# A change to a kernel

A Trainium2 kernel in raw Bass. Each change is traced through the code before it is run; then its result is given, and at the end why.

## The inputs

From the reference program:

~~~python
D_MODEL = 1024
BATCH = 1
SEQ = 512
DEPTH = 1
CHUNK = 64
N_META = 16
LN_EPS = 1e-5
RMS_EPS = 1e-6
HG_HEADS = 8
HG_DK = 128
HG_DV = D_MODEL // HG_HEADS
HG_K_WIDTH = HG_HEADS * HG_DK
HG_V_WIDTH = HG_HEADS * HG_DV
LRU_WIDTH = D_MODEL
LRU_BLOCKS = 8
LRU_BLOCK = LRU_WIDTH // LRU_BLOCKS
CONV_W = 4
LRU_C = 8.0
SPLIT_SIZES = (HG_K_WIDTH, HG_K_WIDTH, HG_V_WIDTH, HG_V_WIDTH, LRU_WIDTH, LRU_WIDTH, D_MODEL, D_MODEL)
IN_COLS = 2 * HG_K_WIDTH + 2 * HG_V_WIDTH + 2 * LRU_WIDTH + 2 * D_MODEL
N_EXPERTS = 64
TOP_K = 6
D_EXPERT = 256
D_SHARED = 256
ROUTED_SCALE = 2.5
EXPERT_BLOCK = 128
DEEPNORM_ALPHA = (2.0 * DEPTH) ** 0.25
DEEPNORM_BETA = (8.0 * DEPTH) ** -0.25
kernel_name = 'hybrid_hgrn2_rglru_moe_block'
~~~

The reference program's inputs, by name, type and shape:

~~~text
x: float32 [1, 512, 1024]
meta_tokens: float32 [16, 1024]
ln_in_g: float32 [1024]
ln_in_b: float32 [1024]
w_in: float32 [1, 1024, 8192]
b_in: float32 [1, 8192]
hg_lb_logits: float32 [2, 1024]
hg_norm_g: float32 [1, 128]
conv_w: float32 [1, 4, 1024]
conv_b: float32 [1, 1024]
lru_wa: float32 [1, 8, 128, 128]
lru_ba: float32 [1, 1024]
lru_wx: float32 [1, 8, 128, 128]
lru_bx: float32 [1, 1024]
lru_lambda: float32 [1, 1024]
w_out: float32 [1, 1024, 1024]
ln1_g: float32 [1, 1024]
ln1_b: float32 [1, 1024]
router_w: float32 [1, 1024, 64]
router_bias: float32 [1, 64]
we_gate: float32 [1, 64, 1024, 256]
we_up: float32 [1, 64, 1024, 256]
we_down: float32 [1, 64, 256, 1024]
ws_gate: float32 [1, 1024, 256]
ws_up: float32 [1, 1024, 256]
ws_down: float32 [1, 256, 1024]
ln2_g: float32 [1, 1024]
ln2_b: float32 [1, 1024]
~~~

## The kernel

This version passes the check below. Parts that the changes do not touch are left out, as marked.

~~~python
from contextlib import ExitStack
import numpy as np
import concourse.bass as bass
from concourse import mybir
P = 128
D = 1024
KB = D // P
META = 16
T = 512
TA = META + T
TT = T // P
HEADS = 8
GROUPS = 8
GQ, GF, GV, GO, GX, GL, GHG, GLRU = range(8)
PAIRS = GROUPS // 2
PARTS = 4
W_ORDER = (GF, GV, GQ, GX, GO, GL, GHG, GLRU)
EARLY = 2
CHUNK = 64
# ... lines 20 to 29 left out
QUAD = 4
QUADS_MAX = ITEMS // QUAD
CHUNK_W = 2048
CHUNKS = 3
PAIR = 2
RING = CHUNKS * QUAD
TAB = 5
MERGED_CHUNK = 4
FAR = 4096.0
ALPHA = 2.0 ** 0.25
LN_EPS, RMS_EPS = 1e-5, 1e-6
# ... lines 41 to 52 left out
class Steps:
    def __init__(self, eng, sem, base=0):
        self.eng, self.sem, self.base, self.n = eng, sem, base, 0
    def __call__(self, ins):
        self.n += 1
        ins.then_inc(self.sem, 1)
        self.eng.wait_ge(self.sem, self.base + self.n)
    def add(self, ins):
        self.n += 1
        ins.then_inc(self.sem, 1)
    def sync(self):
        self.eng.wait_ge(self.sem, self.base + self.n)
def program(nc, a, out, stop=9, dbg=None):
    with ExitStack() as whole:
        sems = {}
        def sem(name):
            if name not in sems:
                sems[name] = whole.enter_context(nc.semaphore(name))
            return sems[name]
        top = [(nc.sbuf_base + 63) // 64 * 64]
        def sb(name, shape, dt=F32, at=None):
            size = int(np.prod(shape[1:])) * (2 if dt == BF16 else 4)
            if at is None:
                at = top[0]
                top[0] += (size + 63) // 64 * 64
                assert top[0] <= nc.sbuf_usable_end, (name, top[0])
            return nc.alloc_sbuf_tensor_at(name, shape, dt, offset=at)
        pair = [whole.enter_context(nc.psum_tensor(f"pair{i}", [P, 1024], F32)) for i in range(4)]
        banks = [pair[i // 2][:, (i % 2) * 512:(i % 2) * 512 + 512] for i in range(8)]
        mem = {}
        mem["ident"] = sb("ident", [P, P])
        mem["ones"] = sb("ones", [P, P])
        mem["acc"] = sb("acc", [P, TT, D])
        raw_at = top[0]
# ... lines 87 to 95 left out
        mem["h1_rows"] = nc.dram_tensor("h1_rows", (T, D), F32, kind="Internal").ap()
        mem["w_raw"] = sb("w_raw", [P, PAIRS, 2, D])
        after_w = top[0]
        front(nc, a, sem, sb, banks, mem, stop, dbg, top, raw_at, ring_end, phase, after_w)
        if stop <= 2:
            return
        top[0] = after_w
        out_and_route(nc, a, sem, sb, banks, pair, mem, stop, dbg, top, phase)
        if stop <= 3:
            return
        top[0] = phase
        experts(nc, a, sem, sb, banks, pair, mem, stop, dbg)
        if stop <= 4:
            dump(nc, sem, dbg, mem["acc"][:, :, :])
            return
        top[0] = phase
        output_norm(nc, a, sem, sb, mem, out)
def project_out(pe, mem, banks, t, n, j):
    return pe.matmul(banks[2 * (t % 2) + n][:, :], mem["merged"][:, j, t * P:(t + 1) * P],
                     mem["w_raw"][:, j // 2, j % 2, n * 512:(n + 1) * 512], start=(j == 0), stop=(j == HEADS - 1))
def front(nc, a, sem, sb, banks, mem, stop, dbg, top, raw_at, ring_end, phase, after_w):
    ident, ones, acc, merged, w_raw = (mem[n] for n in ("ident", "ones", "acc", "merged", "w_raw"))
    low, low_end = [raw_at], raw_at + MERGED_CHUNK * CHUNK_W * 4
    def sb_low(name, shape):
        at = low[0]
        low[0] += int(np.prod(shape[1:])) * 4
        assert low[0] <= low_end
        return sb(name, shape, at=at)
    top[0] = raw_at + (MERGED_CHUNK + 2) * CHUNK_W * 4
    hT = [sb(f"hT{n}", [P, KB, TA], F32R) for n in range(2)]
    par = [sb(f"par{s}", [P, NCOL]) for s in range(2)]
    lw = [sb(f"lw{s}", [P, 2, P]) for s in range(2)]
    cols = sb("cols", [P, 2, KB])
    cmask = sb("cmask", [P, CHUNK])
    mid, mid_end = [top[0]], phase
    def sb_mid(name, shape):
        at = mid[0]
        mid[0] += (int(np.prod(shape[1:])) * 4 + 63) // 64 * 64
        assert mid[0] <= mid_end, (name, mid, mid_end)
        return sb(name, shape, at=at)
    assert top[0] <= ring_end
# ... lines 137 to 144 stand in the diff
    def load_pair(sp, j, m):
        sp.dma_start(w_raw[:, m], a["w_in"][j, :, m]).then_inc(sem(f"w_here_{m}"), 16)
    def split_hi(act, j, n):
# ... lines 148 to 259 stand in the diff
        b = sb_low("b", [P, TA])
        q = sb_low("q", [P, T])
        eq = sb_low("eq", [P, T])
# ... lines 263 to 269 stand in the diff
        vt = sb("vt", [P, TT, P])
        vm = sb_mid("vm", [META, P])
        sc = sb_low("sc", [P, TT, CHUNK])
        S = sb_low("S", [P, NCH, P])
        vT = sb("vT", [P, TA])
        o2 = vT[:, 0:T]
        rms = sb("rms", [P, T])
        y = sb("y", [P, T])
        xr = sb_mid("xr", [P, CONV_W - 1 + TA])
        xc = sb_mid("xc", [P, TA])
        rr = sb_mid("rr", [P, TA])
        ii = sb_mid("ii", [P, TA])
        la = sb_mid("la", [P, TA])
        pp = sb_mid("pp", [P, TA])
        u = sb_mid("u", [P, TA])
# ... lines 285 to 291 stand in the diff
        split_at = (slice(0, TA // 2), slice(TA // 2, TA))
        wide = {GF: (BF_, BQ_), GV: (BV_, BX_), GX: (BX_, BF_)}
        halves = lambda t: t[:, :].rearrange("p (t h s) -> p t h s", t=TT, h=2)
        of_half = lambda bank: bank[:, 0:TT * CHUNK].rearrange("p (t s) -> p t s", t=TT)
        chunked = lambda t: t.rearrange("p (c s) -> p c s", c=NCH)
# ... lines 297 to 305 stand in the diff
                        sp.wait_ge(sem("w_lo_ready"), GROUPS * (j - 1) + 6 + 2 * m)
                        sp.wait_ge(sem("all_cols_here"), 16)
                    load_pair(sp, j, m)
                    if m == 0 and params:
                        load_params(sp, j, s)
            load_head(1, 1)
            with sp.Fori(1, HEADS // 2) as r:
# ... lines 313 to 320 stand in the diff
                for s in range(2):
                    j = 2 * r + s
                    def project(g, bank=None):
                        n = W_ORDER.index(g)
                        to = [(wide[g][i][:, 0:TA // 2], split_at[i]) for i in range(2)] if bank is None else \
# ... lines 326 to 331 stand in the diff
                                                     start=(k == 0 and m == 0), stop=(k == KB - 1 and m == 2))
                        return last
                    pe.wait_ge(sem("hg_taken"), j + 1)
                    pe.wait_ge(sem("l_taken"), j + 1)
                    project(GF).then_inc(pe_sem["f_done"], 1)
                    pe.wait_ge(sem("o_taken"), j + 1)
                    pe.wait_ge(sem("lru_taken"), j + 1)
                    project(GV).then_inc(pe_sem["v_done"], 1)
                    pe.wait_ge(sem("f_taken"), j + 1)
                    project(GQ, BQ_).then_inc(pe_sem["q_done"], 1)
                    pe.wait_ge(sem("v_taken"), j + 1)
                    pe.wait_ge(sem("ri_taken"), j + 1)
                    for t in range(TT):
                        pe.transpose(BV_[:, t * P:(t + 1) * P], vT[:, META + t * P:META + (t + 1) * P], ident[:])
                    pe.transpose(B7[0:META, 128:256], vT[:, 0:META], ident[:]).then_inc(pe_sem["vt_done"], 1)
                    project(GX).then_inc(pe_sem["x_done"], 1)
                    pe.wait_ge(sem("vt_taken"), j + 1)
                    project(GO, BV_).then_inc(pe_sem["o_done"], 1)
                    pe.wait_ge(sem("q_taken"), j + 1)
                    project(GL, BQ_).then_inc(pe_sem["l_done"], 1)
# ... lines 352 to 354 left out
                    pe.transpose(B7[0:META, 256:384], k_st[:, 0:META], ident[:]).then_inc(pe_sem["kt_done"], 1)
# ... lines 356 to 362 left out
                    last.then_inc(pe_sem["ri_done"], 1)
# ... lines 364 to 371 left out
                    last.then_inc(pe_sem["sc_done"], 1)
# ... lines 373 to 378 left out
                    last.then_inc(pe_sem["kv_done"], 1)
                    pe.wait_ge(sem("x_taken"), j + 1)
                    project(GHG, BF_).then_inc(pe_sem["hg_done"], 1)
# ... lines 382 to 391 left out
                    last.then_inc(pe_sem["out_done"], 1)
                    project(GLRU, BX_).then_inc(pe_sem["lru_done"], 1)
                    pe.wait_ge(sem("o2_ready"), j + 1)
                    pe.matmul(B5[:, 0:T], ones[:], o2, start=True, stop=True).then_inc(pe_sem["rms_done"], 1)
            for name in ("o_taken", "l_taken", "hg_taken", "lru_taken"):
                pe.wait_ge(sem(name), HEADS + 1)
            for j in range(HEADS):
                if j % 2 == 0:
                    pe.wait_ge(sem(f"w_here_{j // 2}"), 16 * (HEADS + 1))
                if j == HEADS - 1:
                    pe.wait_ge(sem("merged_done"), HEADS)
                for t in range(EARLY):
                    for n in range(2):
                        last = project_out(pe, mem, banks, t, n, j)
# ... lines 406 to 415 stand in the diff
                    c = lambda n: par[s][:, n:n + 1]
                    act.wait_ge(sem(f"par_here_{s}"), 16 * r + 16)
                    act.wait_ge(pe_sem["f_done"], j + 1)
                    for of, bank in zip(split_at, wide[GF]):
                        last = act.activation(sig_f[:, of], bank[:, 0:TA // 2], ACT.Sigmoid, bias=c(C_BF))
                    last.then_inc(sem("f_taken"), 1)
                    split_hi(act, j, 4)
                    act.wait_ge(sem("f_ready"), j + 1)
                    act.activation(u[:], f[:], ACT.Ln).then_inc(sem("lf_ready"), 1)
                    act.wait_ge(pe_sem["v_done"], j + 1)
                    for of, bank in zip(split_at, wide[GV]):
                        last = act.activation(vT[:, of], bank[:, 0:TA // 2], ACT.Identity, bias=c(C_BV))
                    last.then_inc(sem("v_taken"), 1)
                    split_hi(act, j, 5)
                    act.wait_ge(pe_sem["q_done"], j + 1)
                    act.activation(q_in[:], BQ_[:, 0:T], ACT.Sigmoid, bias=c(C_BQ)).then_inc(sem("sigq_ready"), 1)
                    split_hi(act, j, 6)
                    act.wait_ge(pe_sem["vt_done"], j + 1)
                    act.activation(vm[:], B7[0:META, 128:256], ACT.Copy)
                    act.activation(vt[:].rearrange("p t c -> p (t c)"), BV_[:, 0:T], ACT.Copy).then_inc(sem("vt_taken"), 1)
# ... lines 436 to 444 left out
                    act.wait_ge(pe_sem["x_done"], j + 1)
# ... lines 446 to 449 left out
                    act.wait_ge(pe_sem["o_done"], j + 1)
                    act.activation(sg[0][:], BV_[:, 0:T], ACT.Sigmoid, bias=c(C_BG)).then_inc(sem("sigo_ready"), 1)
                    split_hi(act, j + 1, 0)
                    act.wait_ge(pe_sem["l_done"], j + 1)
                    act.activation(gx[:], BQ_[:, 0:T], ACT.Identity, bias=c(C_BL)).then_inc(sem("l_taken"), 1)
                    act.wait_ge(pe_sem["kt_done"], j + 1)
                    act.activation(kTm[:], B7[0:META, 256:384], ACT.Copy)
                    act.activation(kT[:].rearrange("p t c -> p (t c)"), B4[:, 0:T], ACT.Copy).then_inc(sem("kt_taken"), 1)
                    split_hi(act, j + 1, 1)
                    act.wait_ge(pe_sem["ri_done"], j + 1)
                    act.activation(rr[:, 0:META], B7[:, 32:48], ACT.Sigmoid, bias=c(C_BA))
                    act.activation(rr[:, META:TA], B5[:, 0:T], ACT.Sigmoid, bias=c(C_BA))
                    act.activation(ii[:, 0:META], B7[:, 48:64], ACT.Sigmoid, bias=c(C_BI))
                    act.activation(ii[:, META:TA], B6[:, 0:T], ACT.Sigmoid, bias=c(C_BI)).then_inc(sem("ri_taken"), 1)
                    act.wait_ge(sem("ri_taken"), j + 2)
                    act.wait_ge(sem("gelu_arg"), j + 1)
                    act.activation(gt[:], gt[:], ACT.Sigmoid, scale=GELU_B).then_inc(sem("gelu_sig"), 1)
                    act.activation(la[:], rr[:], ACT.Exp, scale=own[s][:, 2:3])
                    act.activation(pp[:], rr[:], ACT.Tanh, scale=own[s][:, 3:4]).then_inc(sem("a_ready"), 1)
                    act.wait_ge(pe_sem["hg_done"], j + 1)
                    act.activation(sg[1][:], BF_[:, 0:T], ACT.Sigmoid, bias=c(C_BHG)).then_inc(sem("hg_taken"), 1)
                    split_hi(act, j + 1, 2)
                    act.wait_ge(pe_sem["out_done"], j + 1)
                    act.activation(halves(o2)[:, :, 0], of_half(B4), ACT.Square)
                    act.activation(halves(o2)[:, :, 1], of_half(B6), ACT.Square).then_inc(sem("o2_ready"), 1)
                    act.wait_ge(pe_sem["lru_done"], j + 1)
                    act.activation(sg[2][:], BX_[:, 0:T], ACT.Sigmoid, bias=c(C_BLRU)).then_inc(sem("lru_taken"), 1)
                    split_hi(act, j + 1, 3)
                    act.wait_ge(sem("u2_ready"), j + 1)
                    act.activation(pp[:], pp[:], ACT.Sqrt, scale=2.0).then_inc(sem("u_root"), 1)
                    act.wait_ge(pe_sem["rms_done"], j + 1)
                    act.activation(rms[:], B5[:, 0:T], ACT.Sqrt, bias=eps[:], scale=1.0 / P).then_inc(sem("rms_ready"), 1)
        @block.vector
# ... lines 483 to 488 stand in the diff
            v.wait_ge(sem("all_cols_here"), 16)
            st0(v.tensor_scalar(lam[:, 5], all_cols[:, 0], -1.0, None, ALU.mult))
            st0.add(v.tensor_scalar(lam[:, 2], lam[:, 5], 0.0, None, ALU.max))
# ... lines 492 to 497 stand in the diff
            st0(v.tensor_scalar(t_, e_, 2.0, None, ALU.add))
            st0(v.reciprocal(t_, t_))
            st0(v.tensor_tensor(t_, t_, e_, ALU.mult))
            st0(v.tensor_tensor(s2, t_, t_, ALU.mult))
            st0(v.tensor_scalar(ac, s2, 2.0 / 15, 2.0 / 13, ALU.mult, ALU.add))
            for n in (11, 9, 7, 5, 3, 1):
                st0(v.tensor_tensor(ac, ac, s2, ALU.mult))
                st0(v.tensor_scalar(ac, ac, 2.0 / n, None, ALU.add))
            st0(v.tensor_tensor(ac, ac, t_, ALU.mult))
# ... lines 507 to 515 stand in the diff
                    st = Steps(v, sem("dve2_step"), N * j + st0.n)
                    c = lambda n: par[s][:, n:n + 1]
                    v.wait_ge(sem(f"par_here_{s}"), 16 * r + 16)
                    st(v.tensor_copy(own[s][:], derived[:, bass.ds(j, 1)].rearrange("p a n -> p (a n)")))
                    v.wait_ge(sem("f_taken"), j + 1)
                    st(v.tensor_scalar(f[:], sig_f[:], own[s][:, 1:2], own[s][:, 0:1], ALU.mult, ALU.add))
                    v.tensor_scalar(kk[:], f[:], -1.0, 1.0, ALU.mult, ALU.add).then_inc(sem("f_ready"), 1)
                    v.wait_ge(sem("lf_ready"), j + 1)
                    st(v.tensor_tensor_scan(b[:], reset[:], u[:], 0.0, ALU.mult, ALU.add))
                    b4 = b[:, META:TA].rearrange("p (c i s) -> p c i s", c=NCH, i=NSUB)
                    mid = b4[:, :, :, SUB // 2 - 1:SUB // 2]
                    bc = chunked(b[:, META:TA])
                    st.add(v.tensor_tensor(chunked(k_st[:, META:TA]), bc[:, :, CHUNK - 1:CHUNK].broadcast_to([P, NCH, CHUNK]),
                                           bc, ALU.subtract))
                    v.tensor_tensor(k_st[:, 0:META], b[:, META - 1:META].broadcast_to([P, META]), b[:, 0:META],
                                    ALU.subtract).then_inc(sem("kst_arg"), 1)
                    for i in range(NSUB):
                        n = SUB * (i + 1)
                        st.add(v.tensor_tensor(k_in[:, i, :, 0:n], mid[:, :, i].broadcast_to([P, NCH, n]),
                                               bc[:, :, 0:n], ALU.subtract))
                    v.tensor_tensor(eq[:].rearrange("p (c i s) -> p (c i) s", c=NCH, i=NSUB),
                                    b4.rearrange("p c i s -> p (c i) s"),
                                    mid.rearrange("p c i s -> p (c i) s").broadcast_to([P, NCH * NSUB, SUB]),
                                    ALU.subtract).then_inc(sem("args_ready"), 1)
# ... lines 540 to 569 left out
                    v.wait_ge(pe_sem["sc_done"], j + 1)
# ... lines 571 to 573 left out
                    v.wait_ge(pe_sem["kv_done"], j + 1)
# ... lines 575 to 586 left out
                    st(v.reciprocal(u[:], u[:]))
# ... lines 588 to 593 left out
                    st(v.tensor_tensor(gx[:], gx[:], pp[:, META:TA], ALU.mult))
                    v.wait_ge(sem("lru_taken"), j + 2)
                    st(v.tensor_tensor(gx[:], gx[:], sg[2][:], ALU.mult))
                    v.wait_ge(sem("rms_ready"), j + 1)
                    st(v.reciprocal(y[:], rms[:]))
                    for h, bank in enumerate((B4, B6)):
                        st(v.scalar_tensor_tensor(halves(y)[:, :, h], of_half(bank), c(C_NG), halves(y)[:, :, h],
                                                  ALU.mult, ALU.mult))
                    v.wait_ge(sem("o_taken"), j + 2)
# ... lines 603 to 619 stand in the diff
                for n in range(PARTS):
                    split_lo(pool, j + 1, n)
    if stop <= 2:
        dump(nc, sem, dbg, merged[:, :, :])
def load_chunk(sp, a, raw, sem, slot, expert, c):
    src = a["w_gate_up"][expert, :, c] if c < 2 else a["w_down"][expert]
# ... lines 626 to 628 left out
def out_and_route(nc, a, sem, sb, banks, pair, mem, stop, dbg, top, phase):
    ident, ones, acc, merged, raw = (mem[n] for n in ("ident", "ones", "acc", "merged", "raw"))
    h1_rows = mem["h1_rows"]
    g1 = sb("g1", [P, D])
    b1 = sb("b1", [P, D])
    h1T = sb("h1T", [P, KB, T])
    rw = sb("rw", [P, KB, E])
    rbias = sb("rbias", [P, E])
    ws_gu = sb("ws_gu", [P, KB, 2 * F])
    ws_dn = sb("ws_dn", [P, 2, D])
    stats = sb("stats1", [P, TT, 2, 6])
    mv = sb("mv1", [P, TT, 2])
    rs = sb("rs1", [P, TT, 2])
    before = sb("before", [P, P])
# ... lines 643 to 649 left out
    with nc.Block() as block:
        @block.sync
        def _(sp):
            sp.dma_start(g1[:], a["norm_rows"][2:3].broadcast_to([P, D])).then_inc(sem("ln1_here"), 16)
            sp.dma_start(b1[:], a["norm_rows"][3:4].broadcast_to([P, D])).then_inc(sem("ln1_here"), 16)
            for t, n in ((rw, "router_w"), (rbias, "router_bias"), (before, "before"), (before2, "before2"),
                         (steps64, "steps64"), (steps4, "steps4"), (e_col, "e_col"), (iota, "iota"),
                         (onehot, "onehot"), (tok, "tok")):
                src = a[n].broadcast_to([P, E]) if n == "router_bias" else a[n]
                sp.dma_start(t[:], src).then_inc(sem("route_here"), 16)
            sp.dma_start(ws_gu[:], a["ws_gate_up"]).then_inc(sem("shared_here"), 16)
            sp.dma_start(ws_dn[:], a["ws_down"]).then_inc(sem("shared_here"), 16)
            for t in range(TT):
                for c in range(CHUNKS):
                    if ring_slot(t, c) not in (MERGED_CHUNK, MERGED_CHUNK + 1):
                        load_chunk(sp, a, raw, sem, ring_slot(t, c), t, c)
            for t in range(TT):
                sp.wait_ge(sem("h1_ready"), t + 1)
                sp.dma_start(h1_rows[t * P:(t + 1) * P], acc[:, t]).then_inc(sem("h1_stored"), 16)
        @block.tensor
        def _(pe):
            for t in range(EARLY, TT):
                pe.wait_ge(sem("mix_taken"), t - 1)
                for n in range(2):
                    for j in range(HEADS):
                        last = project_out(pe, mem, banks, t, n, j)
                last.then_inc(sem("mix_done"), 1)
            for t in range(TT):
                pe.wait_ge(sem("h1_ready"), t + 1)
                if t >= 2:
                    pe.wait_ge(sem("h1T_taken"), t - 1)
                for k in range(KB):
                    last = pe.transpose(pair[2 + t % 2][:, k * P:(k + 1) * P], acc[:, t, k::KB], ident[:])
                last.then_inc(sem("h1T_done"), 1)
        @block.vector
        def _(v):
            st = Steps(v, sem("ln1_step"))
            def normed(t):
                v.wait_ge(sem("std1_ready"), t + 1)
                st(v.reciprocal(rs[:, t, 0:1], rs[:, t, 1:2]))
                st(v.tensor_scalar(acc[:, t], acc[:, t], mv[:, t, 0:1], rs[:, t, 0:1], ALU.subtract, ALU.mult))
                st(v.tensor_tensor(acc[:, t], acc[:, t], g1[:], ALU.mult))
                v.tensor_tensor(acc[:, t], acc[:, t], b1[:], ALU.add).then_inc(sem("h1_ready"), 1)
            def mixed(t):
                v.wait_ge(sem("mix_done"), t + 1)
                v.scalar_tensor_tensor(acc[:, t], acc[:, t], ALPHA, pair[t % 2][:, :], ALU.mult, ALU.add)\
                 .then_inc(sem("mix_taken"), 1)
                v.wait_ge(sem("mix_taken"), t + 1)
                st.add(v.bn_stats(stats[:, t, 0], acc[:, t, 0:512]))
                st(v.bn_stats(stats[:, t, 1], acc[:, t, 512:1024]))
                st(v.bn_aggr(mv[:, t], stats[:, t]))
                v.tensor_scalar(rs[:, t, 0:1], mv[:, t, 1:2], LN_EPS, None, ALU.add).then_inc(sem("var1_ready"), 1)
            for t in range(EARLY):
                mixed(t)
            v.wait_ge(sem("ln1_here"), 32)
            for t in range(TT):
                normed(t)
                if t + EARLY < TT:
                    mixed(t + EARLY)
        @block.scalar
        def _(act):
            def root(t):
                act.wait_ge(sem("var1_ready"), t + 1)
                act.activation(rs[:, t, 1:2], rs[:, t, 0:1], ACT.Sqrt).then_inc(sem("std1_ready"), 1)
            for t in range(EARLY):
                root(t)
            for t in range(TT):
                if t + EARLY < TT:
                    root(t + EARLY)
                act.wait_ge(sem("h1T_done"), t + 1)
                act.activation(h1T[:, :, t * P:(t + 1) * P], pair[2 + t % 2][:, :].rearrange("p (k c) -> p k c", k=KB),
                               ACT.Copy).then_inc(sem("h1T_taken"), 1)
    top[0] = phase
# ... lines 723 to 731 left out
    norm = sb("norm", [P, TT, 2])
# ... lines 733 to 742 left out
    with nc.Block() as block:
        R, PO, W_, SM = banks[0], banks[1], banks[6], banks[7]
        @block.sync
        def _(sp):
            for n in (MERGED_CHUNK, MERGED_CHUNK + 1):
                load_chunk(sp, a, raw, sem, n, n // CHUNKS, n % CHUNKS)
        @block.tensor
        def _(pe):
# ... lines 751 to 801 left out
        def _(act):
            act.wait_ge(sem("logits_done"), 1)
            act.activation(sc[:].rearrange("p t e -> p (t e)"), R[:, 0:TT * E], ACT.Sigmoid).then_inc(sem("scores_ready"), 1)
            for j in range(2):
                act.wait_ge(sem("shared_up_done"), j + 1)
                act.activation(aT[:, j], banks[2 + j][:, :], ACT.Silu).then_inc(sem("silu_ready"), 1)
            act.wait_ge(sem("pwT_done"), 1)
            act.activation(pwT[:].rearrange("p t c -> p (t c)"), PO[:, :], ACT.Copy).then_inc(sem("pwT_ready"), 1)
        @block.vector
        def _(v):
            st = Steps(v, sem("route_step"))
# ... lines 813 to 843 left out
            for j in range(2):
                v.wait_ge(sem("silu_ready"), j + 1)
                v.wait_ge(sem("shared_up_done"), j + 3)
                v.tensor_tensor(aT[:, j], aT[:, j], banks[4 + j][:, :], ALU.mult).then_inc(sem("a_shared_ready"), 1)
# ... lines 848 to 881 left out
    if stop <= 3:
        dump(nc, sem, dbg, acc[:, :, :])
def experts(nc, a, sem, sb, banks, pair, mem, stop, dbg):
    ident, acc, raw, iota = (mem[n] for n in ("ident", "acc", "raw", "iota"))
    slot_of, table, h1_rows = mem["slot_of"], mem["table"], mem["h1_rows"]
    both = range(PAIR)
# ... lines 888 to 910 left out
    with nc.Block() as block:
        @block.sync
        def _(sp):
            sp.dma_start(tok_row[:], a["tok_row"]).then_inc(sem("tok_row_here"), 16)
            with sp.Fori(1, quads(sp)) as q:
                for h in both:
                    us = [PAIR * h + s for s in both]
                    e = [sp.value_load(mem["expert_of"][0:1, bass.ds(QUAD * q + u, 1)], min_val=0, max_val=E - 1)
                         for u in us]
                    for c in range(2):
                        sp.wait_ge(sem("gu_done"), 2 * (PAIR * q + h - PAIR) + c + 1)
                        for u, expert in zip(us, e):
                            load_chunk(sp, a, raw, sem, ring_slot(u, c), expert, c)
                    sp.wait_ge(sem("y_done"), 2 * (PAIR * q + h - PAIR) + 2)
                    for u, expert in zip(us, e):
                        load_chunk(sp, a, raw, sem, ring_slot(u, 2), expert, 2)
        @block.tensor
        def _(pe):
# ... lines 929 to 1000 left out
        def _(act):
# ... lines 1002 to 1007 left out
            with act.Fori(0, quads(act)) as q:
                for h in both:
# ... lines 1010 to 1014 left out
                    act.activation(aT[:].rearrange("p j s -> p (j s)"), AT, ACT.Copy).then_inc(sem("aT_ready"), 1)
# ... lines 1016 to 1021 left out
        def _(v):
            def build(p, h, q):
                at = slot_of[:, bass.ds(QUAD * q + PAIR * h, PAIR)].rearrange("p u t -> p t u")\
# ... lines 1025 to 1051 left out
            v.sem_inc(sem("sum_free"), ADDS)
            v.wait_ge(sem("tok_row_here"), 16)
            n_quads = quads(v)
            with v.Fori(0, n_quads) as q:
                for h in both:
# ... lines 1057 to 1066 left out
                    for m in range(2):
                        cols = slice(m * 512, (m + 1) * 512)
                        v.wait_ge(sem("y_hi_ready"), 2 * p + m + 1)
                        v.scalar_tensor_tensor(y_lo[:, cols], Y[m], w_now[:, 0:1], y_hi[:, cols].bitcast(F32),
                                               ALU.mult, ALU.subtract).then_inc(sem("y_ready"), 1)
            add_up(PAIR * n_quads)
        @block.gpsimd
        def _(pool):
            def gather(p, h):
                pool.wait_ge(sem("idx_ready"), p + 1)
                pool.sem_inc(sem("gather_begun"), 1)
                pool.wait_ge(sem("h1_stored"), 16 * TT)
                pool.indirect_dma_start(xg[h][:], None, h1_rows, bass.IndirectOffsetOnAxis(ap=idx[h][:, 0:1], axis=0))\
                    .then_inc(sem(f"xg_here_{h}"), 16)
            pool.memset(ST[1][:].bitcast(F32), 0.0).then_inc(sem("ST_ready"), 1)
            for y in (y_hi, y_lo):
                pool.memset(y[:].bitcast(F32), 0.0).then_inc(sem("y_ready"), 1)
            gather(0, 0)
            gather(1, 1)
            n_quads = quads(pool)
            with pool.Fori(0, n_quads) as q:
                for h in both:
                    gather(PAIR * q + h + 2, h)
            for h in both:
                pool.wait_ge(sem(f"xg_here_{h}"), 16 * n_quads + 16)
def output_norm(nc, a, sem, sb, mem, out):
    acc = mem["acc"]
    g2 = sb("g2", [P, D])
    b2 = sb("b2", [P, D])
    stats = sb("stats2", [P, TT, 2, 6])
    mv = sb("mv2", [P, TT, 2])
    rs = sb("rs2", [P, TT, 2])
    with nc.Block() as block:
        @block.sync
        def _(sp):
            sp.dma_start(g2[:], a["norm_rows"][4:5].broadcast_to([P, D])).then_inc(sem("ln2_here"), 16)
            sp.dma_start(b2[:], a["norm_rows"][5:6].broadcast_to([P, D])).then_inc(sem("ln2_here"), 16)
            for t in range(TT):
                sp.wait_ge(sem("out_ready"), t + 1)
                sp.dma_start(out[t * P:(t + 1) * P], acc[:, t]).then_inc(sem("stored"), 16)
            sp.wait_ge(sem("stored"), 16 * TT)
        @block.scalar
        def _(act):
            for t in range(TT):
                act.wait_ge(sem("var2_ready"), t + 1)
                act.activation(rs[:, t, 1:2], rs[:, t, 0:1], ACT.Sqrt).then_inc(sem("std2_ready"), 1)
        @block.vector
        def _(v):
            st = Steps(v, sem("ln2_step"))
            def stats_of(t):
                st(v.bn_stats(stats[:, t, 0], acc[:, t, 0:512]))
                st(v.bn_stats(stats[:, t, 1], acc[:, t, 512:1024]))
                st(v.bn_aggr(mv[:, t], stats[:, t]))
                v.tensor_scalar(rs[:, t, 0:1], mv[:, t, 1:2], LN_EPS, None, ALU.add).then_inc(sem("var2_ready"), 1)
            stats_of(0)
            for t in range(TT):
                if t + 1 < TT:
                    stats_of(t + 1)
                v.wait_ge(sem("std2_ready"), t + 1)
                st(v.reciprocal(rs[:, t, 0:1], rs[:, t, 1:2]))
                st(v.tensor_scalar(acc[:, t], acc[:, t], mv[:, t, 0:1], rs[:, t, 0:1], ALU.subtract, ALU.mult))
                v.wait_ge(sem("ln2_here"), 32)
                st(v.tensor_tensor(acc[:, t], acc[:, t], g2[:], ALU.mult))
                v.tensor_tensor(acc[:, t], acc[:, t], b2[:], ALU.add).then_inc(sem("out_ready"), 1)
def dump(nc, sem, dbg, ap):
    with nc.Block() as block:
        @block.sync
        def _(sp):
            sp.dma_start(dbg, ap).then_inc(sem("dumped"), 16)
            sp.wait_ge(sem("dumped"), 16)
# ... lines 1137 to 1192 left out
~~~

## The check

Each version is built for the chip and then run in the instruction-level simulator with its race detector on. The run must end, and the outputs must be finite and agree with the reference within bounds. A version can fail by a data race, a semaphore race, a deadlock, NaN or inf, wrong values, a read of memory that it has not written, or a refusal by the build. The simulator fills memory that was never written with NaN and refuses most reads of bytes that still belong to an earlier tile. The race detector takes semaphore waits and drains, with what follows from them, as order. Queue order serves between TensorE's matmuls and transposes, except in the row-tile case below; on another engine it does not order a compute instruction's write after an earlier compute instruction's read, whatever the distance. It also counts as data races, when nothing orders them, two engines on one PSUM bank and 32-partition quadrant, reads included; two matmuls from different row tiles of one tiling mode into one bank and quadrant; and two Pool instructions in which different Q7 cores both read or both write the same 16 partitions, the cores being counted from each operand's start partition. A wait on an engine's compute instruction covers its earlier compute instructions. Most reads of SBUF or PSUM bytes last written under another tensor's name are refused, padding included.

## Change 1, to the kernel above

~~~diff
--- before.py
+++ after.py
@@ -137,8 +137,6 @@
     top[0] = after_w
     w = sb("w_parts", [P, PARTS, 2, D], F32R)
     reset = sb("reset", [P, TA])
-    g_row = sb("g_row", [P, D], at=low_end + 4 * T * 4)
-    b_row = sb("b_row", [P, D], at=low_end + 6 * T * 4)
     def load_params(sp, j, s):
         sp.dma_start(par[s][:], a["head_cols"][j]).then_inc(sem(f"par_here_{s}"), 16)
         sp.dma_start(lw[s][:], a["lru_w"][j]).then_inc(sem(f"lw_here_{s}"), 16)
@@ -148,112 +146,24 @@
         act.wait_ge(sem(f"w_here_{n // 2}"), 16 * j + 16)
         act.activation(w[:, n % PARTS, 0], w_raw[:, n // 2, n % 2], ACT.Copy).then_inc(sem("w_hi_ready"), 1)
     def split_lo(pool, j, n):
-        pool.wait_ge(sem("w_hi_ready"), GROUPS * j + n + 1)
+        pool.wait_ge(sem("w_hi_ready"), GROUPS * j + n)
         pool.tensor_tensor(w[:, n % PARTS, 1], w_raw[:, n // 2, n % 2], w[:, n % PARTS, 0].bitcast(F32),
                            ALU.subtract).then_inc(sem("w_lo_ready"), 1)
-    def residual(eng, st, t):
-        st(eng.tensor_tensor(acc[:, t], acc[:, t], g_row[:], ALU.mult))
-        st(eng.tensor_tensor(acc[:, t], acc[:, t], b_row[:], ALU.add))
-    both = top[0]
-    with nc.Block() as block:
-        xin = sb("xin", [P, TT + 1, D])
-        stats = sb("stats", [P, TT + 1, 2, 6])
-        mv = sb("mv", [P, TT + 1, 2])
-        rs = sb("rs", [P, TT + 1, 2])
-        h = [sb_low(f"h{n}", [P, T]) for n in range(4)]
-        hm = sb_low("hm", [P, KB, META])
-        x_here = [sem(f"x_here{t}") for t in range(TT + 1)]
-        consts, rows_here = sem("consts_here"), sem("rows_here")
-        var_ready, std_ready, xn_ready = sem("var_ready"), sem("std_ready"), sem("xn_ready")
-        tr_ready = sem("tr_ready")
-        @block.sync
-        def _(sp):
-            for t in range(TT):
-                sp.dma_start(xin[:, t], a["x"][t * P:(t + 1) * P]).then_inc(x_here[t], 16)
-            sp.dma_start(xin[0:META, TT], a["meta"]).then_inc(x_here[TT], 16)
-            sp.dma_start(ident[:], a["ident"]).then_inc(consts, 16)
-            sp.dma_start(cols[:, 0:2], a["norm_cols"]).then_inc(consts, 16)
-            sp.dma_start(cmask[:], a["cmask"]).then_inc(consts, 16)
-            sp.dma_start(reset[:], a["reset"]).then_inc(consts, 16)
-            load_pair(sp, 0, 0)
-            load_params(sp, 0, 0)
-            for m in range(1, PAIRS):
-                load_pair(sp, 0, m)
-            sp.dma_start(g_row[:], a["norm_rows"][0:1].broadcast_to([P, D])).then_inc(rows_here, 16)
-            sp.dma_start(b_row[:], a["norm_rows"][1:2].broadcast_to([P, D])).then_inc(rows_here, 16)
-        @block.vector
-        def _(v):
-            st = Steps(v, sem("dve_step"))
-            st.add(v.memset(ones[:], 1.0))
-            for t in range(TT + 1):
-                n = P if t < TT else META
-                v.wait_ge(x_here[t], 16)
-                st.add(v.bn_stats(stats[0:n, t, 0], xin[0:n, t, 0:512]))
-                st(v.bn_stats(stats[0:n, t, 1], xin[0:n, t, 512:1024]))
-                st(v.bn_aggr(mv[0:n, t], stats[0:n, t]))
-                v.tensor_scalar(rs[0:n, t, 0:1], mv[0:n, t, 1:2], LN_EPS, None, ALU.add).then_inc(var_ready, 1)
-            for t in range(TT + 1):
-                n = P if t < TT else META
-                v.wait_ge(std_ready, t + 1)
-                st(v.reciprocal(rs[0:n, t, 0:1], rs[0:n, t, 1:2]))
-                v.tensor_scalar(acc[:, t] if t < TT else xin[0:n, t], xin[0:n, t], mv[0:n, t, 0:1], rs[0:n, t, 0:1],
-                                ALU.subtract, ALU.mult).then_inc(xn_ready, 1)
-            v.wait_ge(consts, 64)
-            for k in range(KB):
-                v.wait_ge(sem("h_ready"), k + 1)
-                st(v.tensor_copy(hT[0][:, k, META:TA], h[k % 4][:]))
-                v.tensor_tensor(hT[1][:, k, META:TA], h[k % 4][:], hT[0][:, k, META:TA].bitcast(F32), ALU.subtract)\
-                 .then_inc(sem("h_split"), 1)
-            v.wait_ge(tr_ready, KB + 1)
-            for k in range(KB):
-                st.add(v.tensor_scalar(hm[:, k], banks[4][:, k * META:(k + 1) * META], cols[:, 0, k:k + 1],
-                                       cols[:, 1, k:k + 1], ALU.mult, ALU.add))
-            st.sync()
-            st(v.tensor_copy(hT[0][:, :, 0:META], hm[:]))
-            v.tensor_tensor(hT[1][:, :, 0:META], hm[:], hT[0][:, :, 0:META].bitcast(F32), ALU.subtract)
-        @block.scalar
-        def _(act):
-            for t in range(TT + 1):
-                n = P if t < TT else META
-                act.wait_ge(var_ready, t + 1)
-                act.activation(rs[0:n, t, 1:2], rs[0:n, t, 0:1], ACT.Sqrt).then_inc(std_ready, 1)
-            act.wait_ge(consts, 64)
-            for k in range(KB):
-                act.wait_ge(tr_ready, k + 1)
-                if k >= 4:
-                    act.wait_ge(sem("h_split"), k - 3)
-                act.activation(h[k % 4][:], banks[k % 4][:, 0:T], ACT.Identity, scale=cols[:, 0, k:k + 1],
-                               bias=cols[:, 1, k:k + 1]).then_inc(sem("h_ready"), 1)
-                if k % 2:
-                    split_hi(act, 0, k // 2)
-        @block.tensor
-        def _(pe):
-            pe.wait_ge(consts, 64)
-            pe.wait_ge(xn_ready, TT + 1)
-            for k in range(KB):
-                if k >= 4:
-                    pe.wait_ge(sem("h_ready"), k - 3)
-                for t in range(TT):
-                    last = pe.transpose(banks[k % 4][:, t * P:(t + 1) * P], acc[:, t, k::KB], ident[:])
-                last.then_inc(tr_ready, 1)
-            for k in range(KB):
-                last = pe.transpose(banks[4][:, k * META:(k + 1) * META], xin[0:META, TT, k::KB],
-                                    ident[0:META, 0:META])
-            last.then_inc(tr_ready, 1)
-        @block.gpsimd
-        def _(pool):
-            for n in range(PARTS):
-                split_lo(pool, 0, n)
-    if stop <= 1:
-        dump(nc, sem, dbg, acc[:, :, :])
-        return
-    top[0] = both
     low[0] = raw_at
     with nc.Block() as block:
         all_cols = sb("all_cols", [P, 3, HEADS])
         lam = sb("lam", [P, 6, HEADS])
         derived = sb("derived", [P, HEADS, 4])
         own = [sb(f"own{s}", [P, 4]) for s in range(2)]
+        eps = sb("eps", [P, 1])
+        both = top[0]
+        xin = sb("xin", [P, TT + 1, D])
+        stats = sb("stats", [P, TT + 1, 2, 6])
+        mv = sb("mv", [P, TT + 1, 2])
+        rs = sb("rs", [P, TT + 1, 2])
+        hx = [sb_low(f"hx{n}", [P, T]) for n in range(4)]
+        hm = sb_low("hm", [P, KB, META])
+        top[0], low[0] = both, raw_at
         sig_f = sb_low("sig_f", [P, TA])
         f = sb_low("f", [P, TA])
         kk = sb_low("kk", [P, TA])
@@ -263,7 +173,10 @@
         eb = sb_low("eb", [P, T])
         q_in = sb_low("q_in", [P, T])
         q_st = sb_low("q_st", [P, T])
+        rows_at = low[0]
         k_in = sb_low("k_in", [P, NSUB, NCH, CHUNK])
+        g_row = sb("g_row", [P, D], at=rows_at)
+        b_row = sb("b_row", [P, D], at=rows_at + D * 4)
         k_st = sb("k_st", [P, TA])
         kT = sb("kT", [P, TT, P])
         kTm = sb_mid("kTm", [META, P])
@@ -285,7 +198,6 @@
         gx = sb_mid("gx", [P, T])
         gt = sb_mid("gt", [P, T])
         sg = [sb(f"sg{i}", [P, T]) for i in range(3)]
-        eps = sb("eps", [P, 1])
         BF_, BQ_, BV_, BX_ = banks[0], banks[1], banks[2], banks[3]
         B4, B7 = banks[6], banks[7]
         B5, B6 = banks[4], banks[5]
@@ -297,9 +209,25 @@
         per_head = ("f_done q_done v_done vt_done x_done o_done l_done hg_done lru_done kt_done ri_done sc_done "
                     "kv_done out_done rms_done").split()
         pe_sem = {n: sem("pe_" + n) for n in per_head}
+        order = (TT,) + tuple(range(TT))
+        rows = lambda t: P if t < TT else META
+        normed = lambda t: acc[:, t] if t < TT else xin[0:META, TT]
+        HI_ON_ACT = (2, 5)
         @block.sync
         def _(sp):
             sp.dma_start(all_cols[:], a["all_cols"]).then_inc(sem("all_cols_here"), 16)
+            sp.dma_start(xin[0:META, TT], a["meta"]).then_inc(sem(f"x_here{TT}"), 16)
+            for t in range(TT):
+                sp.dma_start(xin[:, t], a["x"][t * P:(t + 1) * P]).then_inc(sem(f"x_here{t}"), 16)
+                if t == 0:
+                    sp.dma_start(ident[:], a["ident"]).then_inc(sem("ident_here"), 16)
+                    sp.dma_start(cols[:, 0:2], a["norm_cols"]).then_inc(sem("cols_here"), 16)
+            load_pair(sp, 0, 0)
+            load_params(sp, 0, 0)
+            sp.dma_start(cmask[:], a["cmask"]).then_inc(sem("masks_here"), 16)
+            sp.dma_start(reset[:], a["reset"]).then_inc(sem("masks_here"), 16)
+            for m in range(1, PAIRS):
+                load_pair(sp, 0, m)
             def load_head(j, s, params=True):
                 for m in range(PAIRS):
                     if m < 2:
@@ -313,8 +241,25 @@
                 for s in range(2):
                     load_head(2 * r + s, s)
             load_head(HEADS, 0, False)
+            sp.wait_ge(pe_sem["sc_done"], HEADS)
+            sp.dma_start(g_row[:], a["norm_rows"][0:1].broadcast_to([P, D])).then_inc(sem("rows_here"), 16)
+            sp.dma_start(b_row[:], a["norm_rows"][1:2].broadcast_to([P, D])).then_inc(sem("rows_here"), 16)
         @block.tensor
         def _(pe):
+            pe.wait_ge(sem("ident_here"), 16)
+            pe.wait_ge(sem("xn_ready"), 1)
+            for k in range(KB):
+                last = pe.transpose(banks[KB - 1][:, k * META:(k + 1) * META], xin[0:META, TT, k::KB],
+                                    ident[0:META, 0:META])
+            last.then_inc(sem("meta_turned"), 1)
+            for t in range(TT):
+                pe.wait_ge(sem("xn_ready"), t + 2)
+                for k in range(KB):
+                    if t == 0 and k == KB - 1:
+                        pe.wait_ge(sem("meta_split"), 1)
+                    last = pe.transpose(banks[k][:, t * P:(t + 1) * P], acc[:, t, k::KB], ident[:])
+                    if t == TT - 1:
+                        last.then_inc(sem("tr_ready"), 1)
             for name in ("o_taken", "ri_taken", "l_taken", "hg_taken", "lru_taken"):
                 pe.sem_inc(sem(name), 1)
             with pe.Fori(0, HEADS // 2) as r:
@@ -326,6 +271,10 @@
                             [(bank[:, 0:T], slice(META, TA))]
                         pe.wait_ge(sem("w_lo_ready"), GROUPS * j + n + 1)
                         for k in range(KB):
+                            if g == GF:
+                                if k == 0:
+                                    pe.wait_ge(sem("h_ready"), 2)
+                                pe.wait_ge(sem("h_split"), k + 1)
                             for m, (pw, ph) in enumerate(((0, 0), (0, 1), (1, 0))):
                                 for o, of in to:
                                     last = pe.matmul(o, w[:, n % PARTS, pw, k * P:(k + 1) * P], hT[ph][:, k, of],
@@ -406,10 +355,36 @@
             last.then_inc(sem("mix_done"), EARLY)
         @block.scalar
         def _(act):
+            def root(i):
+                t, n = order[i], rows(order[i])
+                act.wait_ge(sem("var_ready"), i + 1)
+                act.activation(rs[0:n, t, 1:2], rs[0:n, t, 0:1], ACT.Sqrt).then_inc(sem("std_ready"), 1)
+            def norm(i):
+                t, n = order[i], rows(order[i])
+                act.wait_ge(sem("scale_ready"), i + 1)
+                act.activation(normed(t), xin[0:n, t], ACT.Identity, scale=rs[0:n, t, 0:1], bias=rs[0:n, t, 1:2])\
+                   .then_inc(sem("xn_ready"), 1)
             act.wait_ge(sem("eps_ready"), 1)
             act.wait_ge(sem("lam_ready"), 1)
             act.activation(lam[:, 1], lam[:, 0], ACT.Exp)
             act.activation(derived[:, :, 0], derived[:, :, 1], ACT.Sigmoid).then_inc(sem("elam_ready"), 1)
+            root(0)
+            for i in range(TT):
+                root(i + 1)
+                norm(i)
+            norm(TT)
+            act.wait_ge(sem("cols_here"), 16)
+            for k in range(KB):
+                act.wait_ge(sem("tr_ready"), k + 1)
+                if k >= 4:
+                    act.wait_ge(sem("h_split"), k - 3)
+                act.activation(hx[k % 4][:], banks[k][:, 0:T], ACT.Identity, scale=cols[:, 0, k:k + 1],
+                               bias=cols[:, 1, k:k + 1]).then_inc(sem("h_ready"), 1)
+                if k in HI_ON_ACT:
+                    act.wait_ge(sem("h_ready"), k + 1)
+                    act.activation(hT[0][:, k, META:TA], hx[k % 4][:], ACT.Copy).then_inc(sem("h_hi"), 1)
+                if k in (1, 4, 7):
+                    split_hi(act, 0, (1, 4, 7).index(k) + 1)
             with act.Fori(0, HEADS // 2) as r:
                 for s in range(2):
                     j = 2 * r + s
@@ -483,6 +458,7 @@
         def _(v):
             N = 38
             st0 = Steps(v, sem("dve2_step"))
+            st0.add(v.memset(ones[:], 1.0))
             st0.add(v.memset(k_in[:], 0.0))
             st0.add(v.memset(xr[:, 0:3], 0.0))
             v.memset(eps[:], RMS_EPS).then_inc(sem("eps_ready"), 1)
@@ -492,6 +468,33 @@
             st0.add(v.tensor_tensor(derived[:, :, 1], all_cols[:, 1], all_cols[:, 2], ALU.subtract))
             st0(v.tensor_tensor(lam[:, 0], lam[:, 5], all_cols[:, 0], ALU.min))
             v.sem_inc(sem("lam_ready"), 1)
+            def stats_of(i):
+                t, n = order[i], rows(order[i])
+                v.wait_ge(sem(f"x_here{t}"), 16)
+                st0.add(v.bn_stats(stats[0:n, t, 0], xin[0:n, t, 0:512]))
+                st0(v.bn_stats(stats[0:n, t, 1], xin[0:n, t, 512:1024]))
+                st0(v.bn_aggr(mv[0:n, t], stats[0:n, t]))
+                v.tensor_scalar(rs[0:n, t, 0:1], mv[0:n, t, 1:2], LN_EPS, None, ALU.add).then_inc(sem("var_ready"), 1)
+            def scale_of(i):
+                t, n = order[i], rows(order[i])
+                v.wait_ge(sem("std_ready"), i + 1)
+                st0(v.reciprocal(rs[0:n, t, 0:1], rs[0:n, t, 1:2]))
+                v.scalar_tensor_tensor(rs[0:n, t, 1:2], mv[0:n, t, 0:1], -1.0, rs[0:n, t, 0:1],
+                                       ALU.mult, ALU.mult).then_inc(sem("scale_ready"), 1)
+            stats_of(0)
+            for i in range(TT):
+                stats_of(i + 1)
+                scale_of(i)
+                if i == 1:
+                    col = lambda n: cols[:, n].rearrange("p (k m) -> p k m", m=1).broadcast_to([P, KB, META])
+                    v.wait_ge(sem("cols_here"), 16)
+                    v.wait_ge(sem("meta_turned"), 1)
+                    st0(v.tensor_tensor(hm[:], banks[KB - 1][:, 0:P].rearrange("p (k m) -> p k m", k=KB), col(0), ALU.mult))
+                    st0(v.tensor_tensor(hm[:], hm[:], col(1), ALU.add))
+                    st0(v.tensor_copy(hT[0][:, :, 0:META], hm[:]))
+                    v.tensor_tensor(hT[1][:, :, 0:META], hm[:], hT[0][:, :, 0:META].bitcast(F32), ALU.subtract)\
+                     .then_inc(sem("meta_split"), 1)
+            scale_of(TT)
             v.wait_ge(sem("elam_ready"), 1)
             e_, t_, s2, ac = lam[:, 1], lam[:, 3], lam[:, 4], lam[:, 5]
             st0.add(v.tensor_scalar(derived[:, :, 1], derived[:, :, 0], -1.0, 1.0, ALU.mult, ALU.add))
@@ -507,9 +510,17 @@
             st0(v.tensor_tensor(ac, ac, lam[:, 2], ALU.add))
             st0.add(v.tensor_scalar(derived[:, :, 2], ac, -8.0, None, ALU.mult))
             st0(v.tensor_scalar(derived[:, :, 3], ac, 8.0, None, ALU.mult))
-            v.wait_ge(sem("rows_here"), 32)
-            for t in range(TT // 2):
-                residual(v, st0, t)
+            for k in range(KB):
+                v.wait_ge(sem("h_ready"), k + 1)
+                if k in HI_ON_ACT:
+                    v.wait_ge(sem("h_hi"), HI_ON_ACT.index(k) + 1)
+                else:
+                    st0(v.tensor_copy(hT[0][:, k, META:TA], hx[k % 4][:]))
+                v.tensor_tensor(hT[1][:, k, META:TA], hx[k % 4][:], hT[0][:, k, META:TA].bitcast(F32), ALU.subtract)\
+                 .then_inc(sem("h_split"), 1)
+            v.wait_ge(sem("w_hi_ready"), 1)
+            v.tensor_tensor(w[:, 1, 1], w_raw[:, 0, 1], w[:, 1, 0].bitcast(F32), ALU.subtract).then_inc(sem("w_lo_ready"), 1)
+            v.wait_ge(sem("masks_here"), 32)
             with v.Fori(0, HEADS // 2) as r:
                 for s in range(2):
                     j = 2 * r + s
@@ -603,17 +614,23 @@
                     st(v.tensor_tensor(y[:], y[:], sg[0][:], ALU.mult))
                     v.wait_ge(sem("hg_taken"), j + 2)
                     st(v.tensor_tensor(y[:], y[:], sg[1][:], ALU.mult))
-                    v.wait_ge(sem("residual_done"), 1)
                     v.tensor_tensor(merged[:, bass.ds(j, 1), :].rearrange("p a t -> p (a t)"), y[:], gx[:],
                                     ALU.add).then_inc(sem("merged_done"), 1)
                     assert st.n == N, st.n
+            st1 = Steps(v, sem("residual_step"))
+            v.wait_ge(sem("rows_here"), 32)
+            for t in range(TT):
+                st1(v.tensor_tensor(acc[:, t], acc[:, t], g_row[:], ALU.mult))
+                st1(v.tensor_tensor(acc[:, t], acc[:, t], b_row[:], ALU.add))
         @block.gpsimd
         def _(pool):
-            gst = Steps(pool, sem("pool_step"))
-            pool.wait_ge(sem("rows_here"), 32)
-            for t in range(TT // 2, TT):
-                residual(pool, gst, t)
-            pool.sem_inc(sem("residual_done"), 1)
+            pool.wait_ge(sem("w_here_0"), 16)
+            pool.tensor_copy(w[:, 0, 0], w_raw[:, 0, 0]).then_inc(sem("w_hi_first"), 1)
+            pool.wait_ge(sem("w_hi_first"), 1)
+            pool.tensor_tensor(w[:, 0, 1], w_raw[:, 0, 0], w[:, 0, 0].bitcast(F32), ALU.subtract).then_inc(sem("w_lo_ready"), 1)
+            pool.wait_ge(sem("w_lo_ready"), 2)
+            for n in range(2, PARTS):
+                split_lo(pool, 0, n)
             with pool.Fori(0, HEADS) as j:
                 for n in range(PARTS, GROUPS):
                     split_lo(pool, j, n)
~~~

### Trace

1. The hunks, in order:
- `g_row`, `b_row` leave their old place above `low_end`.
- `split_lo` waits for `w_hi_ready` one lower. `residual` and the whole first block go. `xin`, `stats`, `mv`, `rs`, `hx`, `hm` are now allocated in the main block, then `top` and `low` are rewound so head tensors overlay them.
- `g_row`, `b_row` go onto `k_in`.
- `eps` moves below `both`. Helper names `order`, `rows`, `normed`, `HI_ON_ACT` are added.
- Sync: input loads move here; row loads follow `sc_done` = HEADS.
- Tensor: meta and token transposes; `project(GF)` gains `h_ready` and `h_split` waits.
- Scalar: roots, normalisation, `hx`, two hi copies, `split_hi(act, 0, 1..3)`.
- Vector: `ones`, statistics, scales, meta split, h split, and the low half of weight 1 into `w[:, 1, 1]` with an increment of `w_lo_ready`.
- Vector tail: the residual moves after the heads; `residual_done` goes.
- Pool: hi and lo of weight 0, then a wait for `w_lo_ready` 2, then n = 2, 3.

2. Start-up cycle? Vector runs `stats_of(0)`, `stats_of(1)`, `scale_of(0)`. Scalar runs `root(0)`, `root(1)`, `norm(0)`. `std_ready` 1 gives `scale_ready` 1, which gives `xn_ready` 1, and TensorE turns the meta rows. At i = 1 vector waits for `meta_turned` 1, which needs only `xn_ready` 1. At t = 0, k = 7 TensorE waits for `meta_split`, which vector gives inside i = 1. The last trip, `norm(4)`, needs `scale_of(4)`, after `std_ready` 5 from `root(4)` at i = 3. `elam_ready` is incremented before `root(0)`. No cycle.

3. rs columns: variance goes to column 0, the root to column 1, the reciprocal to column 0 after `std_ready`, and `-mean*rstd` to column 1 after `st0` has waited for the reciprocal. Scalar reads both after `scale_ready`. Scale and bias are per-partition columns, legal for an ACTIVATE. Closed.

4. PSUM at the start: does vector's read of bank 7 meet TensorE writing there? `pe.wait_ge(sem("meta_split"), 1)` stands before the first token write to bank 7; vector's last bank read precedes that increment through `st0`. Scalar reads bank k only after `tr_ready` k+1, which is the last of the four writes to it. GF writes banks 0 and 1, after `h_ready` 2. GV's banks 2 and 3 were read by scalar before `h_split` 8, already required by GF at k = 7. Closed for banks.

5. hx ring: scalar rewrites slot k % 4 at k = 4 after `h_split` 1, at k = 7 after `h_split` 4. For k = 2 and 5 the hi half comes from scalar, and vector waits `h_hi` 1 and 2 before subtracting. TensorE waits `h_split` k+1, which covers `h_hi` transitively, and also the earlier meta halves. Closed.

6. Overlays: `hx` takes 8192 bytes and `hm` 512 from `raw_at`; `sig_f`, `f`, `kk`, `b` take 4 * 2112 = 8448, and `q` follows. The first loop write there is `sig_f`, after `f_done`, which implies `h_split` 8, so the readers have ended. `k_in` begins at 8448 + 5 * 2048 = 18688, past 8704, so its early memset touches neither. `xin`, `rs` and `mv` are last read before `xn_ready` 5, which TensorE waited for before `f_done`. `eps`, `lam`, `derived` lie below `both`. Closed.

7. `g_row` and `b_row` on `k_in`: 8192 bytes. NSUB's definition is left out; with 4 sub-blocks `k_in` is 4 * 8 * 64 * 4 = 8192 and matches. SP's wait on `sc_done` HEADS follows the last TensorE use of `k_in`. Vector waits `rows_here` 32, both loads in full. With the residual last on vector, `acc` has no other user: transposes ended long before. Closed as far as printed. Space growth is a few hundred bytes from the small tensors; the total cannot be formed.

8. `w_hi_ready` count: scalar supplies n = 1, 2, 3, giving 1, 2, 3; pool's n = 0 uses `w_hi_first`. Index 8j + n is then reached at count 8j + n. For j = 0, n = 4 the count is 4; for head 1, n = 0 it is 8. `split_lo`'s shifted wait fits. SP's reload waits of 8(j-1) + 6 + 2m count `w_lo_ready`, which still gets eight per head. Closed.

9. `w_lo_ready` in head 0 now has two producers. Pool: `pool.tensor_tensor(w[:, 0, 1], ...).then_inc(sem("w_lo_ready"), 1)`. Vector: `v.tensor_tensor(w[:, 1, 1], ...).then_inc(sem("w_lo_ready"), 1)`. Are they ordered? Vector's waits before its increment are `x_here`, `std_ready`, `cols_here`, `meta_turned`, `elam_ready`, `h_ready`, `h_hi` and `w_hi_ready` 1. None descends from pool, whose only earlier signals are `w_hi_first` and `w_lo_ready`. Pool's increment waits only for `w_here_0` and its own copy. The two are concurrent.

10. Which waits see it? Pool's wait for 2 needs both increments, and later increments follow it. TensorE's GV wait is also 2, so it needs both. GF has index 0 in `W_ORDER`, so at j = 0 TensorE executes `pe.wait_ge(sem("w_lo_ready"), 1)`. Either increment meets that. If vector's came first, TensorE would read `w[:, 0, 0]` and `w[:, 0, 1]` while pool might still write them.

11. Does another TensorE wait close step 10? Those that follow, `h_ready` 2 and `h_split` 1 to 8, are raised by scalar and vector without pool. `hg_taken` and `l_taken` at 1 are TensorE's own increments. Nothing else carries pool's completion before the first GF matmul. In time pool's work waits only for a weight load while vector's comes after the entire normalisation, so values would likely be right in one run; the order is by timing only. The engine overview in the Trainium skill says engines run in parallel and synchronise only through semaphores, so timing is no order.

12. Remaining: vector's write of `w[:, 1, 1]` precedes pool's n = 5 write through the wait for 2, and `w_raw` reuse waits for 6, covering both readers. `masks_here` 32 covers `reset` and `cmask` for vector. `ones` is written on vector ahead of the `f_ready` chain that precedes `o2_ready`. Pool touches only SBUF. No further fault.

13. Weighing: buffers, banks and counts close. The one open place is the wait for `w_lo_ready` 1, which unordered increments from pool and vector can meet. The ambiguity exists on every schedule, whereas wrong data or a data race would need vector to overtake pool. The forecast is a semaphore race on `w_lo_ready`.

Verdict before the run: it fails with a semaphore race (chance of passing: 24 in 100).

### Result

The version failed with a semaphore race.

~~~text
SemaphoreRace: DVE (I-1526) increments semaphore 130:w_lo_ready from 1 to 2 and is not ordered after PE (I-323)'s wait for it >= 1, which can be met by Pool (I-1901) (incremented it to 1) and also by this update: on hardware the wait may pass after either.
~~~

## Trying a fix

Step 9 of the trace finds the unordered producers, and step 10 the wait they can meet. PE (I-323) is the head 0 GF wait for at least 1, Pool (I-1901) the low half of weight 0, and DVE (I-1526) the low half into `w[:, 1, 1]`, taking `w_lo_ready` to 2. Vector must follow Pool's increment.

~~~diff
--- before.py
+++ after.py
@@ -520,4 +520,5 @@
                  .then_inc(sem("h_split"), 1)
             v.wait_ge(sem("w_hi_ready"), 1)
+            v.wait_ge(sem("w_lo_ready"), 1)
             v.tensor_tensor(w[:, 1, 1], w_raw[:, 0, 1], w[:, 1, 0].bitcast(F32), ALU.subtract).then_inc(sem("w_lo_ready"), 1)
             v.wait_ge(sem("masks_here"), 32)
~~~

With the new wait only Pool can supply the first count, and vector's increment follows the one that TensorE's wait counts. Pool's first increment needs only `w_here_0` and its own copy, so no cycle arises, and Pool's wait for 2 still needs both producers. No count or space changes. The remaining risk is a second fault hidden by the first, perhaps in left-out lines or the overlaid tensors; the printed chains close, so passing is likely. Chance of passing: 86 in 100.

The patched version passed the check.

The run confirms that one added wait on vector clears the reported race and that no other fault shows in the simulator; the patched version was not run on a chip. The patch cures the fault and keeps the split between the two engines. It gives up vector's freedom to form weight 1's low half before Pool ends weight 0's. A separate semaphore for weight 1, awaited by Pool and TensorE, should also order the reads, if every wait on `w_lo_ready` that counts vector's unit is adjusted; that form was not run.

## Why change 1 failed

The rule that decides the case: an increment that a wait did not count is safe when it is ordered after the wait, or after the increments that the wait counted. Vector's was ordered after neither. Before the change Pool alone raised `w_lo_ready`, through `split_lo`, so its units came in one engine's order.

A chip is exposed too: engines synchronise only through semaphores, as the Trainium skill's architecture page says. If vector came first, GF could read `w[:, 0]` before Pool finished. That order was not run, and vector's long normalisation makes it unlikely.

The trace in hindsight. The forecast was right. Step 10 decided it, with steps 9 and 11 holding. Step 9's list, "Vector's waits before its increment are", leaves out `all_cols_here` 16 and the engine's own step waits; neither comes from Pool, so the finding stands. Step 2's "needs only `xn_ready` 1" leaves out TensorE's wait for `ident_here` 16; that is a load, so no cycle follows. Step 7 rests on left-out lines: NSUB and the `sc_done` matmuls are not printed, and it says so only in part. The patched version's pass supports the closures of steps 2 to 8 in the simulator.

To carry over. When a change splits one counting semaphore's increments between two engines, check each wait on it: if an increment that the wait is not meant to count can help to meet it, and the waiting engine's earlier waits cover neither that increment nor the counted ones, that increment must be ordered after the wait, or after the increments that the wait does count.
